# A change to a kernel

A Trainium2 kernel in raw Bass. Each change is traced through the code before it is run; then its result is given, and at the end why.

## The inputs

From the reference program:

~~~python
D_MODEL = 2048
BATCH = 1
SEQ = 256
DEPTH = 2
DEC_BATCH = 1
DEC_SEQ = 32
PAST_LEN = 256
CHUNK = 64
N_MIXERS = 2
N_LRU_LAYERS = (DEPTH + 1) // 2
N_POOL_LAYERS = DEPTH // 2
D_RNN = D_MODEL
LRU_HEADS = 8
LRU_BLOCK = D_RNN // LRU_HEADS
CONV_WIDTH = 4
LRU_C = 8.0
POOL_WINDOWS = (2, 4, 8, 16)
POOL_GROUPS = 4
POOL_GROUP_DIM = D_MODEL // POOL_GROUPS
POOL_STATE = max(POOL_WINDOWS) - 1
MOE_GROUPS = 4
MOE_EXPERTS_PER_GROUP = 4
N_EXPERTS = MOE_GROUPS * MOE_EXPERTS_PER_GROUP
MOE_TOP_K = 2
D_EXPERT = 512
DEEPNORM_ALPHA = (2.0 * DEPTH) ** 0.25
DEEPNORM_BETA = (8.0 * DEPTH) ** -0.25
LN_EPS = 1e-5
kernel_name = "hawk_pool_hmoe_stream_step"
F32 = jnp.float32
~~~

The reference program's inputs, by name, type and shape:

~~~text
x_prompt: float32 [1, 256, 2048]
x_sample: float32 [1, 32, 2048]
state_lru_h: float32 [1, 1, 2048]
state_lru_conv: float32 [1, 1, 3, 2048]
state_pool: float32 [1, 1, 15, 2048]
lru_w_in: float32 [1, 2048, 4096]
lru_conv_w: float32 [1, 4, 2048]
lru_conv_b: float32 [1, 2048]
lru_w_a: float32 [1, 8, 256, 256]
lru_b_a: float32 [1, 8, 256]
lru_w_x: float32 [1, 8, 256, 256]
lru_b_x: float32 [1, 8, 256]
lru_lambda: float32 [1, 2048]
lru_w_out: float32 [1, 2048, 2048]
pool_w: float32 [1, 4, 512, 512]
pool_scale: float32 [1, 2048]
ln_g: float32 [2, 2, 2048]
ln_b: float32 [2, 2, 2048]
moe_router_g_w: float32 [2, 2048, 4]
moe_router_g_b: float32 [2, 4]
moe_router_e_w: float32 [2, 2048, 16]
moe_router_e_b: float32 [2, 16]
moe_w_gate_up: float32 [2, 16, 2048, 1024]
moe_w_down: float32 [2, 16, 512, 2048]
~~~

## The kernel

This version passes the check below. Parts that the changes do not touch are left out, as marked.

~~~python
import numpy as np
import concourse.bass as bass
# ... lines 3 to 8 stand in the diff
AX = mybir.AxisListType
D = 2048
KD = D // 128
TP, TS = 256, 32
T = TP + TS
TILES = [(0, 128), (128, 128), (256, 32)]
HEADS = 8
CW = 4
TG = TP + TS + CW - 1
SEAM = TP + CW - 2
UX = TG + CW - 1
NG, NE = 4, 4
FE = 512
KF = FE // 128
# ... lines 23 to 28 stand in the diff
SLOT0 = 4
C_OUT = 3 * HEADS
# ... lines 31 to 41 stand in the diff
def dmas_of(n):
    return 2 if n < C_OUT and n % 3 == 2 else 1
def ready_at(n):
# ... lines 45 to 50 stand in the diff
    def start(self, i, per):
        self.i, self.per, self.n = i, per, 0
    def __call__(self, ins):
        self.n += 1
        ins.then_inc(self.sem, 1)
# ... lines 56 to 58 left out
def encoder_step(nc, A, O):
    ctx = ExitStack()
    with ctx:
        def sb(name, shape, dt=F32):
            return ctx.enter_context(nc.sbuf_tensor(name, shape, dt))
        def sem(name):
# ... lines 65 to 73 stand in the diff
        ident = sb("ident", [128, 128])
        ones = sb("ones", [128, 128])
        onesd = sb("onesd", [128, 128])
        before = sb("before", [128, 128])
        iota_i = sb("iota_i", [128, 128], I32)
# ... lines 79 to 85 stand in the diff
        half_bx = sb("half_bx", [128, KD])
# ... lines 87 to 100 left out
        gate4 = sb("gate4", [128, 3, 4])
# ... lines 102 to 110 left out
        slotno = sb("slotno", [128, 3, 1])
        route_f = sb("route_f", [128, 8])
        route_i = sb("route_i", [1, 2, 8], I32)
        ps = ctx.enter_context(nc.psum_tensor("ps", [128, 8, 512], F32))
        def carve(tensor, at, *shape):
            n = int(np.prod(shape))
            v = tensor[:, at:at + n]
# ... lines 118 to 148 stand in the diff
        lam_exp = sem("lam_exp")
        vself = sem("vself")
        tr_full = [sem(f"tr_full{i}") for i in range(4)]
# ... lines 152 to 164 left out
        var_ready = [sem(f"var_ready{i}") for i in range(4)]
# ... lines 166 to 172 stand in the diff
        ex_out = [sem(f"ex_out{i}") for i in two]
# ... lines 174 to 187 stand in the diff
        cst_done, cstT_full, cstT_ready = sem("cst_done"), sem("cstT_full"), sem("cstT_ready")
        pst_full, pst_copied = sem("pst_full"), sem("pst_copied")
        pext_ready, pool_diff = sem("pext_ready"), sem("pool_diff")
        out_st, out_y = sem("out_st"), sem("out_y")
# ... lines 192 to 198 left out
        def ring_at(n):
            return ring[:, slot_of(n), :]
        block = ctx.enter_context(nc.Block())
        @block.sync
        def _(eng):
# ... lines 204 to 207 left out
            def lru_head(h, hh, it):
                for j in range(3):
# ... lines 210 to 219 left out
                    else:
                        if it is not None:
                            need = eng.snap(it * 6 + (n - NSLOT + 1))
                            eng.wait_ge(chunks_done, need)
                        for a, w in enumerate((w_a, w_x)):
                            src = w[bass.ds(h * (256 * 256), 256 * 256)]\
                                .rearrange("(k p j) -> p k j", k=2, p=128)
                            eng.dma_start(dst[:, a * 512:(a + 1) * 512].rearrange("p (k j) -> p k j", k=2), src)\
                               .then_inc(ring_ready[slot_of(n)], 16)
# ... lines 229 to 234 left out
            for i in range(N_OUT):
                n = C_OUT + i
# ... lines 237 to 250 stand in the diff
                        n += 1
            extra = 0
            for l, base in enumerate((C_MOE0, C_MOE1)):
# ... lines 254 to 264 stand in the diff
                with eng.If(n_win > NG):
                    with eng.Fori(NG, n_win) as w:
# ... lines 267 to 270 left out
                if l == 0:
                    extra = eng.snap(n_win - NG)
# ... lines 273 to 279 left out
        def _(eng):
            eng.memset(ident[:, :], 0.0).then_inc(consts, 1)
            eng.memset(before[:, :], 1.0).then_inc(consts, 1)
            eng.memset(ones[:, :], 1.0).then_inc(consts, 1)
            eng.memset(onesd[:, :], 1.0 / D).then_inc(consts, 1)
            eng.wait_ge(consts, 4)
            eng.affine_select(out=ident[:, :], in_=ident[:, :], compare_op=ALU.not_equal, fill=1.0, base=0,
                              pattern=[[-1, 128]], channel_multiplier=1).then_inc(consts, 1)
# ... lines 288 to 299 stand in the diff
            rows(V_CW, A["lru_conv_w"].rearrange("l w (b p) -> (l w b) p", p=128))
            rows(V_CB, A["lru_conv_b"].rearrange("l (b p) -> (l b) p", p=128))
# ... lines 302 to 304 left out
            rows(V_LNG, A["ln_g"].rearrange("l j (b p) -> (l j b) p", p=128))
            rows(V_LNB, A["ln_b"].rearrange("l j (b p) -> (l j b) p", p=128))
# ... lines 307 to 320 stand in the diff
                        continue
                    i, q = n // 4, n % 4
                    t0, m = TILES[i]
                    eng.wait_ge(tr_full[which], n + 1)
# ... lines 325 to 327 left out
                    else:
# ... lines 329 to 344 stand in the diff
            eng.activation(mark[0:1, 31:32], tiny[0:1, 0:1], ACT.Copy).then_inc(ri_read, 1)
            with eng.Fori(0, HEADS // 2) as it:
                for hh in range(2):
                    h = it * 2 + hh
                    eng.wait_ge(chunks_done, it * 6 + (3 * hh + 1))
# ... lines 350 to 354 left out
                    eng.wait_ge(chunks_done, it * 6 + (3 * hh + 2))
                    eng.wait_ge(head_done, it * 2 + (hh + 1))
                    eng.activation(GS[:, :, 0:T], ps[:, 2:4, 0:T], ACT.Square).then_inc(gsq_ready, 1)
# ... lines 358 to 395 left out
            def moe(l):
# ... lines 397 to 402 left out
                if l == 0:
                    eng.wait_ge(cstT_full, 1)
                    eng.activation(cstT[:, :], ps[:, 2, 0:128], ACT.Copy).then_inc(cstT_ready, 1)
# ... lines 406 to 408 left out
                    for j, o in enumerate(dst):
                        eng.dma_start(o.rearrange("(b p) -> b p", p=128), cstT[j:128:8, :]).then_inc(out_st, 16)
# ... lines 411 to 432 stand in the diff
                if l == 0:
                    act_extra.append(eng.snap(n_win - NG))
            act_extra = []
# ... lines 436 to 449 stand in the diff
            layer_norm(3, 3)
            evacuate_x(3, False, range(12))
            eng.wait_ge(out_st, 160)
        @block.tensor
# ... lines 454 to 464 stand in the diff
                    t0, m = TILES[i]
                    if to_feature and q == 0:
                        eng.wait_ge(x_in[i], 16)
                    if n >= 4 and which in (0, 3):
                        eng.wait_ge((tr_act if n % 2 == 0 else tr_dve)[which], (n - 4) // 2 + 1)
                    elif n >= 4:
                        eng.wait_ge(tr_act[which], n - 3)
                    for b in range(4):
                        k = 4 * q + b
                        if to_feature:
                            last = nc.tensor.transpose(ps[:, 4 + n % 4, b * 128:b * 128 + m],
                                                       xtok[0:m, i, k * 128:(k + 1) * 128], ident[0:m, 0:m])
                        else:
# ... lines 478 to 495 stand in the diff
            with eng.Fori(0, HEADS // 2) as it:
                for hh in range(2):
                    for j in range(2):
                        n = 3 * hh + j
                        eng.wait_ge(ring_ready[slot_of(n)], it * (16 * dmas_of(n)) + ready_at(n))
                        if j == 1:
                            eng.wait_ge(gelu_done, it * 2 + (hh + 1))
                        wv = ring_at(n).rearrange("p (k c) -> p k c", c=256)
                        for b in range(2):
                            if j == 0:
                                eng.wait_ge(u_copied, it * 4 + (2 * hh + b + 1))
                            for k in range(KD):
                                last = mm(ps[:, 2 * j + b, 0:T], wv[:, k, b * 128:(b + 1) * 128], xT[:, k, :],
# ... lines 509 to 522 left out
            for i in range(N_OUT):
# ... lines 524 to 527 left out
                wv = ring_at(n).rearrange("p (k c) -> p k c", c=256)
                for b in range(2):
                    for k in range(KD):
                        last = mm(ps[:, (2 * i + b) % 6, 0:T], wv[:, k, b * 128:(b + 1) * 128], yT[:, k, :],
                                  start=(k == 0), stop=(k == KD - 1))
                last.then_inc(chunks_done, 1)
            def layer_norm(n):
                for k in range(KD):
                    eng.wait_ge(sq_ready[n], k + 1)
                    mm(ps[:, 6, 0:T], onesd[:, :], sq[:, k % 2, :], start=(k == 0), stop=(k == KD - 1))\
                        .then_inc(sq_used[n], 1)
# ... lines 539 to 544 stand in the diff
                    for k in range(KD):
                        if i == 0:
                            eng.wait_ge(x_ready[2 * l], k + 1)
                        last = mm(o, xT[:, k, t0:t0 + m], wrT[:, l, :, k], start=False, stop=(k == KD - 1))
                last.then_inc(lg_done[l], 1)
# ... lines 550 to 555 left out
                for j in range(3):
                    last = mm(ps[:, 1, 16:20], ones[:, :], Gh[:, j, :], start=(j == 0), stop=(j == 2))
                last.then_inc(cnt_done[l], 1)
                transpose_x(1 + l, False, range(4, 12))
                if l == 0:
                    eng.wait_ge(cst_done, 1)
# ... lines 562 to 632 stand in the diff
                    pe_extra.append(eng.snap(n_win - NG))
            pe_extra = []
            layer_norm(0)
# ... lines 636 to 649 stand in the diff
                eng.wait_ge(pool_diff, g + 1)
                eng.wait_ge(ring_ready[slot_of(n)], pe_extra[0] * 64 + ready_at(n))
                wv = ring_at(n)[:, 0:2048].rearrange("p (k j) -> p k j", k=4)
                if g >= 1:
                    eng.wait_ge(z_ready[2], 4 * g)
                for b in range(4):
                    for k in range(4):
# ... lines 657 to 663 stand in the diff
            eng.wait_ge(x_ready[3], KD)
            transpose_x(3, False)
        @block.vector
        def _(eng):
            V = nc.vector
            link = SelfOrder(eng, vself)
            TS_, TT_, STT = V.tensor_scalar, V.tensor_tensor, V.scalar_tensor_tensor
# ... lines 671 to 685 left out
            def signal(s, n=1):
                marks.append(0)
                c = len(marks)
                V.memset(mark[0:1, c:c + 1], 0.0).then_inc(s, n)
# ... lines 690 to 700 left out
            signal(uext_free, 1)
            signal(gelu_done, 1)
# ... lines 703 to 712 stand in the diff
            TS_(half_bx[:, :], prmT[:, V_BX * KD:(V_BX + 1) * KD], 0.5, None, ALU.mult)
# ... lines 714 to 803 left out
            def moe(l):
# ... lines 805 to 868 left out
                for x in range(MORE):
                    link(TS_(t4[:, :], mbase[:, :], float(x), None, ALU.is_le))
                    link(TT_(t4[:, :], t4[:, :], gidx[:, :], ALU.mult))
# ... lines 872 to 914 stand in the diff
                eng.wait_ge(zall[1 + 2 * l], 1)
# ... lines 916 to 924 stand in the diff
                    STT(z[:, k, :], ps[:, b, 0:T], prmT[:, c:c + 1], z[:, k, :], ALU.mult, ALU.add)\
# ... lines 926 to 931 left out
            eng.wait_ge(x_ready[1], KD)
            Ls = PW + TP
            for g in range(NG):
                win = 2 << g
# ... lines 936 to 942 stand in the diff
# ... lines 943 to 966 left out
_INS = ["x_prompt", "x_sample", "state_lru_h", "state_lru_conv", "state_pool", "lru_w_in", "lru_conv_w", "lru_conv_b",
        "lru_w_a", "lru_b_a", "lru_w_x", "lru_b_x", "lru_lambda", "lru_w_out", "pool_w", "pool_scale", "ln_g", "ln_b",
        "moe_router_g_w", "moe_router_g_b", "moe_router_e_w", "moe_router_e_b", "moe_w_gate_up", "moe_w_down"]
_OUTS = [("y_prompt", (1, TP, D)), ("y_sample", (1, TS, D)), ("lru_h_prompt", (1, 1, D)),
# ... lines 971 to 977 left out
    A = {name: nc.dram_tensor(f"in_{name}", arrays[f"in_{name}"].shape, F32, kind="ExternalInput").ap() for name in _INS}
    O = {name: nc.dram_tensor(f"out_{name}", shape, F32, kind="ExternalOutput").ap() for name, shape in _OUTS}
# ... lines 980 to 982 left out
~~~

## The check

Each version is built for the chip and then run in the instruction-level simulator with its race detector on. The run must end, and the outputs must be finite and agree with the reference within bounds. A version can fail by a data race, a semaphore race, a deadlock, NaN or inf, wrong values, a read of memory that it has not written, or a refusal by the build. The simulator fills memory that was never written with NaN and refuses most reads of bytes that still belong to an earlier tile. The race detector takes semaphore waits and drains, with what follows from them, as order. Queue order serves between TensorE's matmuls and transposes, except in the row-tile case below; on another engine it does not order a compute instruction's write after an earlier compute instruction's read, whatever the distance. It also counts as data races, when nothing orders them, two engines on one PSUM bank and 32-partition quadrant, reads included; two matmuls from different row tiles of one tiling mode into one bank and quadrant; and two Pool instructions in which different Q7 cores both read or both write the same 16 partitions, the cores being counted from each operand's start partition. A wait on an engine's compute instruction covers its earlier compute instructions. Most reads of SBUF or PSUM bytes last written under another tensor's name are refused, padding included.

## Change 1, to the kernel above

~~~diff
--- before.py
+++ after.py
@@ -3,6 +3,7 @@
 from concourse import mybir
 from contextlib import ExitStack
 F32 = mybir.dt.float32
+F32R = mybir.dt.float32r
 I32 = mybir.dt.int32
 ALU = mybir.AluOpType
 ACT = mybir.ActivationFunctionType
@@ -23,6 +24,7 @@
 W = 96
 MORE = T // (W + 1)
 PW = 15
+PT = TS + PW
 ALPHA = 4.0 ** 0.25
 EPS = 1e-5
 NSLOT, SLOT = 6, 4096
@@ -31,11 +33,19 @@
 N_OUT = 8
 C_MOE0 = C_OUT + N_OUT
 PER_WIN = 24
+DN_WIN = 8
 C_POOL = C_MOE0 + NG * PER_WIN
 C_MOE1 = C_POOL + NG
-GU_DONE = [4, 8, 14, 20]
-DN_DONE = [10, 16, 22, 24]
+DONE_MOE0 = C_MOE0
+DONE_POOL = DONE_MOE0 + NG * DN_WIN
+DONE_MOE1 = DONE_POOL + NG
+NPART, PART = 4, 512
+PARTS_CHUNK = SLOT // PART
+PARTS_GU = 4 * PARTS_CHUNK
+PARTS_WIN = NE * PARTS_GU
 WINDOW_ORDER = [("gu", 0), ("gu", 1), ("dn", 0), ("gu", 2), ("dn", 1), ("gu", 3), ("dn", 2), ("dn", 3)]
+KINDS = [kind for kind, e in WINDOW_ORDER for _ in range(4 if kind == "gu" else 2)]
+WINDOW_POS = {we: sum(4 if k == "gu" else 2 for k, _ in WINDOW_ORDER[:i]) for i, we in enumerate(WINDOW_ORDER)}
 V_CW, V_CB, V_BA, V_BX, V_LAM, V_LNG, V_LNB, V_SCALE, V_H0, V_CONV0 = 0, 4, 5, 6, 7, 8, 12, 16, 17, 18
 def slot_of(n):
     return (n + SLOT0) % NSLOT
@@ -45,6 +55,7 @@
     return 16 * sum(dmas_of(m) for m in range(n % NSLOT, n + 1, NSLOT))
 LRU_LINKS = 28
 MOE_LINKS = 5
+CREDIT = 16
 class SelfOrder:
     def __init__(self, eng, sem):
         self.eng, self.sem, self.n, self.i, self.per = eng, sem, 0, None, 0
@@ -65,9 +76,9 @@
             return ctx.enter_context(nc.semaphore(name))
         ring = sb("ring", [128, NSLOT, SLOT])
         xT = sb("xT", [128, KD, T])
-        z = sb("z", [128, KD, T])
+        z = xT
         xtok = sb("xtok", [128, 3, D])
-        arena = sb("arena", [128, 7616])
+        arena = sb("arena", [128, 4096])
         prmT = sb("prmT", [128, 24 * KD])
         wrT = sb("wrT", [128, 2, 20, KD])
         brow = sb("brow", [1, 2, 20])
@@ -79,7 +90,7 @@
         iota_f = sb("iota_f", [128, 128])
         valid = sb("valid", [128, 3, 1])
         rcount = sb("rcount", [128, 16])
-        poolpre = sb("poolpre", [128, KD, PW])
+        poolpre = sb("poolpre", [128, PW, KD])
         cst = sb("cst", [128, KD, 8])
         cstT = sb("cstT", [128, 128])
         half_ba = sb("half_ba", [128, KD])
@@ -118,31 +129,35 @@
             names = " ".join("abc"[:len(shape)])
             kw = {"abc"[i]: s for i, s in enumerate(shape[1:], 1)}
             return v.rearrange(f"p ({names}) -> p {names}", **kw) if len(shape) > 1 else v
-        xg = carve(arena, 0, KD, W)
-        osb = carve(arena, 1536, D)
-        act = [carve(arena, 3584 + 384 * i, KF, W) for i in range(2)]
-        th = carve(arena, 4352, KF * W)
-        P = carve(arena, 5120, 3, W)
-        S = carve(arena, 5408, T)
-        gbc = carve(arena, 5696, NE, W)
-        grep = arena[:, 6080:7616].rearrange("p (i e c) -> p i e c", i=3, e=NE)
+        whi = sb("whi", [128, NPART, PART], F32R)
+        wlo = sb("wlo", [128, NPART, PART], F32R)
+        xhi = sb("xhi", [128, KD, W], F32R)
+        xlo = sb("xlo", [128, KD, W], F32R)
+        osb = carve(arena, 0, D)
+        act = [carve(arena, 2048 + 384 * i, KF, W) for i in range(2)]
+        th = carve(arena, 2816, FE)
+        P = carve(arena, 3328, 3, W)
+        S = carve(arena, 3616, T)
+        gslot = carve(arena, 3904, NE)
         prow = carve(sq[:, :, :].rearrange("p a t -> p (a t)"), 0, 3, 128)
-        wrow = [(arena[0:16, l * 2560:l * 2560 + 512].rearrange("k (p g) -> k p g", g=4),
-                 arena[0:16, l * 2560 + 512:(l + 1) * 2560].rearrange("k (p g) -> k p g", g=16)) for l in range(2)]
-        pstrow = arena[0:PW, 5120:5120 + D]
-        prow_out = arena[0:PW, 0:2 * D].rearrange("r (s d) -> r s d", s=2)
-        zf = z[:, :, :].rearrange("p k t -> p (k t)")
-        UC, GG, GS, TR, TX, AA, TL = [carve(zf, i * 2 * TG, 2, TG) for i in range(7)]
+        xTf = xT[:, :, :].rearrange("p k t -> p (k t)")
+        wbase = [arena, xTf]
+        wrow = [(b[0:16, 0:512].rearrange("k (p g) -> k p g", g=4),
+                 b[0:16, 512:2560].rearrange("k (p g) -> k p g", g=16)) for b in wbase]
+        pstrow = arena[0:120, 2560:2816].rearrange("r (a p) -> r a p", a=2)
+        prow_out = arena[0:PT, 0:D]
+        UC, GG, GS, TR, TX, AA, TL = [carve(arena, i * 2 * TG, 2, TG) for i in range(7)]
         xtf = xtok[:, :, :].rearrange("p i d -> p (i d)")
         yT = carve(xtf, 0, KD, T)
         PX = PW + TP + PW + TS
         pext, pa, pb = [carve(xtf, i * 4 * PX, 4, PX) for i in range(3)]
         pdiff = [carve(xtf, 12 * PX + i * 4 * T, 4, T) for i in range(2)]
         x_in = [sem(f"x_in{i}") for i in range(3)]
-        prm_in, wr_in, pst_in = sem("prm_in"), sem("wr_in"), sem("pst_in")
+        prm_in, wr_in, pst_in, brow_in = sem("prm_in"), sem("wr_in"), sem("pst_in"), sem("brow_in")
         consts = sem("consts")
         ring_ready = [sem(f"ring_ready{i}") for i in range(NSLOT)]
         chunks_done = sem("chunks_done")
+        hi_ready, lo_ready, parts_used = sem("hi_ready"), sem("lo_ready"), sem("parts_used")
         init_tr = sem("init_tr")
         init_cp = sem("init_cp")
         derived = sem("derived")
@@ -166,7 +181,7 @@
         std_ready = [sem(f"std_ready{i}") for i in range(4)]
         norm_q = [sem(f"norm_q{i}") for i in range(4)]
         x_ready = [sem(f"x_ready{i}") for i in range(4)]
-        ax_ready = [sem(f"ax_ready{i}") for i in range(3)]
+        ax_ready = [sem(f"ax_ready{i}") for i in range(2)]
         two = range(2)
         lg_done = [sem(f"lg_done{i}") for i in two]
         ex_in = [sem(f"ex_in{i}") for i in two]
@@ -174,14 +189,13 @@
         oh_ready = [sem(f"oh_ready{i}") for i in two]
         cnt_done = [sem(f"cnt_done{i}") for i in two]
         route_ready = [sem(f"route_ready{i}") for i in two]
-        grep_ready = [sem(f"grep_ready{i}") for i in two]
         P_ready = [sem(f"P_ready{i}") for i in two]
         aux_full = [sem(f"aux_full{i}") for i in two]
         aux_act = [sem(f"aux_act{i}") for i in two]
         aux_dve = [sem(f"aux_dve{i}") for i in two]
         th_ready = [sem(f"th_ready{i}") for i in two]
-        gu_free = [sem(f"gu_free{i}") for i in two]
-        act_ready = [sem(f"act_ready{i}") for i in two]
+        gated = [sem(f"gated{i}") for i in two]
+        xhi_ready = [sem(f"xhi_ready{i}") for i in two]
         o_act = [sem(f"o_act{i}") for i in two]
         o_dve = [sem(f"o_dve{i}") for i in two]
         vmoe = [sem(f"vmoe{i}") for i in two]
@@ -237,14 +251,28 @@
                 eng.wait_ge(chunks_done, n - NSLOT + 1)
                 eng.dma_start(ring_at(n).rearrange("p (k c) -> p k c", c=256), w_out[:, :, i * 256:(i + 1) * 256])\
                    .then_inc(ring_ready[slot_of(n)], 16)
-            def window_loads(l, group, seq, base):
+            def window_loads(l, group, seq, base, first=False):
+                def snap(v):
+                    return v if isinstance(v, int) else eng.snap(v)
                 n = base
+                done = DONE_MOE0 if l == 0 else DONE_MOE1
                 for kind, e in WINDOW_ORDER:
                     for c in range(4 if kind == "gu" else 2):
                         w, per_expert, k = (gu_w[l], D * 2 * FE, 4) if kind == "gu" else (dn_w[l], FE * D, 2)
-                        at = eng.snap(group * (NE * per_expert) + (e * per_expert + c * 128 * SLOT))
-                        need = eng.snap(seq * PER_WIN + (n - NSLOT + 1))
-                        eng.wait_ge(chunks_done, need)
+                        at = snap(group * (NE * per_expert) + (e * per_expert + c * 128 * SLOT))
+                        p = n - base
+                        last = (p - NSLOT) % PER_WIN
+                        before_w = 0 if p >= NSLOT else 1
+                        upto = KINDS[:last + 1]
+                        dn_need = snap(seq * DN_WIN + (done + upto.count("dn") - before_w * DN_WIN))
+                        lo_need = snap(seq * PARTS_WIN + (l * NG * PARTS_WIN + CREDIT + PARTS_CHUNK *
+                                           (upto.count("gu") - before_w * KINDS.count("gu"))))
+                        if first and before_w:
+                            eng.wait_ge(chunks_done, snap(seq * DN_WIN + (done - NSLOT + 1 + p)))
+                        elif KINDS[last] == "dn":
+                            eng.wait_ge(chunks_done, dn_need)
+                        else:
+                            eng.wait_ge(lo_ready, lo_need)
                         src = w[bass.ds(at, 128 * SLOT)].rearrange("(k p f) -> p k f", k=k, p=128)
                         dst = ring_at(n).rearrange("p (k f) -> p k f", k=k)
                         eng.dma_start(dst, src).then_inc(ring_ready[slot_of(n)], 16)
@@ -254,11 +282,16 @@
                 if l == 1:
                     for g in range(NG):
                         n = C_POOL + g
-                        need = eng.snap(extra * PER_WIN + (n - NSLOT + 1))
-                        eng.wait_ge(chunks_done, need)
+                        if g < 2:
+                            lo_need = eng.snap(extra * PARTS_WIN + (CREDIT + NG * PARTS_WIN - (1 - g) * PARTS_CHUNK))
+                            eng.wait_ge(lo_ready, lo_need)
+                        else:
+                            need = eng.snap(extra * DN_WIN + (DONE_POOL - 4 + (g - 1)))
+                            eng.wait_ge(chunks_done, need)
                         eng.dma_start(ring_at(n)[:, 0:2048].rearrange("p (k j) -> p k j", k=4), pool_w[g])\
                            .then_inc(ring_ready[slot_of(n)], 16)
-                with eng.Fori(0, NG) as w:
+                window_loads(l, 0, extra, base, first=True)
+                with eng.Fori(1, NG) as w:
                     window_loads(l, eng.snap(w + 0), eng.snap(w + extra), base)
                 eng.wait_ge(route_ready[l], 1)
                 n_win = eng.value_load(route_i[0:1, l, 0:1], min_val=NG, max_val=NG + MORE)
@@ -288,12 +321,20 @@
             eng.affine_select(out=before[:, :], in_=before[:, :], compare_op=ALU.is_gt, fill=0.0, base=0,
                               pattern=[[1, 128]], channel_multiplier=-1).then_inc(consts, 1)
             eng.iota(iota_i[:, :], pattern=[[1, 128]], base=0, channel_multiplier=0).then_inc(consts, 1)
-            for n in range(3):
+            for l in two:
+                eng.wait_ge(tr_full[1 + l], 12)
                 for k in range(KD):
-                    eng.wait_ge(x_ready[n], k + 1)
-                    eng.tensor_scalar(z[:, k, :], xT[:, k, :], ALPHA, None, ALU.mult).then_inc(ax_ready[n], 1)
+                    eng.tensor_scalar(xT[:, k, :], xT[:, k, :], ALPHA, None, ALU.mult).then_inc(ax_ready[l], 1)
         @block.scalar
         def _(eng):
+            for l in two:
+                eng.dma_start(wbase[l][0:16, 0:512],
+                              A["moe_router_g_w"][l].rearrange("(k p) g -> k (p g)", p=128)).then_inc(wr_in, 16)
+                eng.dma_start(wbase[l][0:16, 512:2560],
+                              A["moe_router_e_w"][l].rearrange("(k p) g -> k (p g)", p=128)).then_inc(wr_in, 16)
+            prows = A["state_pool"][0, 0].rearrange("r (k p) -> (r k) p", p=128)
+            for a in range(2):
+                eng.dma_start(pstrow[:, a, :], prows[a * 120:(a + 1) * 120, :]).then_inc(pst_in, 16)
             def rows(v, src):
                 r0, q = (v % 8) * KD, v // 8
                 eng.dma_start(prow[r0:r0 + src.shape[0], q, :], src).then_inc(prm_in, 16)
@@ -307,14 +348,6 @@
             rows(V_SCALE, A["pool_scale"].rearrange("l (b p) -> (l b) p", p=128))
             rows(V_H0, A["state_lru_h"].rearrange("l n (b p) -> (l n b) p", p=128))
             rows(V_CONV0, A["state_lru_conv"].rearrange("l n w (b p) -> (l n w b) p", p=128))
-            for l in two:
-                eng.dma_start(arena[0:16, l * 2560:l * 2560 + 512],
-                              A["moe_router_g_w"][l].rearrange("(k p) g -> k (p g)", p=128)).then_inc(wr_in, 16)
-                eng.dma_start(arena[0:16, l * 2560 + 512:(l + 1) * 2560],
-                              A["moe_router_e_w"][l].rearrange("(k p) g -> k (p g)", p=128)).then_inc(wr_in, 16)
-                eng.dma_start(brow[0:1, l, 0:4], A["moe_router_g_b"][l:l + 1, :]).then_inc(wr_in, 16)
-                eng.dma_start(brow[0:1, l, 4:20], A["moe_router_e_b"][l:l + 1, :]).then_inc(wr_in, 16)
-            eng.dma_start(pstrow, A["state_pool"][0, 0]).then_inc(pst_in, 16)
             def evacuate_x(which, to_feature, part):
                 for n in part:
                     if n % 2 and which in (0, 3):
@@ -329,16 +362,19 @@
                         o = xtok[0:m, i, q * 512:(q + 1) * 512]
                         s = ps[0:m, 4 + n % 4, :]
                     eng.activation(o, s, ACT.Copy).then_inc(tr_act[which], 1)
-            eng.wait_ge(init_tr, 1)
+            for l in two:
+                eng.dma_start(brow[0:1, l, 0:4], A["moe_router_g_b"][l:l + 1, :]).then_inc(brow_in, 16)
+                eng.dma_start(brow[0:1, l, 4:20], A["moe_router_e_b"][l:l + 1, :]).then_inc(brow_in, 16)
+            for l in two:
+                eng.wait_ge(init_tr, 1 + l)
+                eng.activation(wrT[:, l, :, :].rearrange("p j k -> p (j k)"), ps[:, 1 + l, 0:320], ACT.Copy)\
+                   .then_inc(init_cp, 1)
+            eng.wait_ge(init_tr, 3)
+            eng.activation(poolpre[:, :, :].rearrange("p r k -> p (r k)"), ps[:, 3, 0:KD * PW], ACT.Copy)\
+               .then_inc(init_cp, 1)
+            eng.wait_ge(init_tr, 4)
             eng.activation(prmT[:, 0:336], ps[:, 0, 0:336], ACT.Copy).then_inc(init_cp, 1)
             evacuate_x(0, True, range(12))
-            for l in two:
-                eng.wait_ge(init_tr, 2 + l)
-                eng.activation(wrT[:, l, :, :].rearrange("p j k -> p (j k)"), ps[:, 1 + l, 0:320], ACT.Copy)\
-                   .then_inc(init_cp, 1)
-            eng.wait_ge(init_tr, 4)
-            eng.activation(poolpre[:, :, :].rearrange("p k r -> p (k r)"), ps[:, 3, 0:KD * PW], ACT.Copy)\
-               .then_inc(init_cp, 1)
             eng.wait_ge(derived, 1)
             eng.activation(sp[1][:, :], sp[0][:, :], ACT.Exp, scale=-1.0).then_inc(lam_exp, 1)
             eng.activation(mark[0:1, 30:31], tiny[0:1, 0:1], ACT.Copy).then_inc(u_copied, 2)
@@ -411,22 +447,40 @@
                 eng.wait_ge(route_ready[l], 1)
                 n_win = eng.value_load(route_i[0:1, l, 0:1], min_val=NG, max_val=NG + MORE)
                 base = C_MOE0 if l == 0 else C_MOE1
+                done = DONE_MOE0 if l == 0 else DONE_MOE1
                 with eng.Fori(0, n_win) as w:
                     seq = w if l == 0 else w + act_extra[0]
-                    eng.wait_ge(aux_full[l], w * 22 + 1)
+                    def high_parts(e, part):
+                        n0 = base + WINDOW_POS["gu", e]
+                        for q in part:
+                            n, at = n0 + q // PARTS_CHUNK, q % PARTS_CHUNK
+                            if at == 0:
+                                eng.wait_ge(ring_ready[slot_of(n)], seq * 64 + ready_at(n))
+                            eng.wait_ge(parts_used, seq * PARTS_WIN + ((l * NG + 0) * PARTS_WIN + e * PARTS_GU + q + 1))
+                            eng.activation(whi[:, q % NPART, :], ring_at(n)[:, at * PART:(at + 1) * PART], ACT.Copy)\
+                               .then_inc(hi_ready, 1)
+                    def transposed(e):
+                        eng.wait_ge(aux_full[l], w * 26 + (7 + e))
+                        eng.activation(act[e % 2][:, :, :].rearrange("p f w -> p (f w)"), ps[:, 6 + e % 2, 0:KF * W],
+                                       ACT.Copy).then_inc(aux_act[l], 1)
+                    high_parts(0, range(NPART))
+                    eng.wait_ge(aux_full[l], w * 26 + 1)
                     eng.activation(S[0:W, :], ps[0:W, 6, 0:T], ACT.Copy).then_inc(aux_act[l], 1)
-                    eng.wait_ge(aux_full[l], w * 22 + 2)
-                    eng.activation(gbc[:, :, :], ps[:, 7, 0:NE * W].rearrange("p (e w) -> p e w", e=NE), ACT.Copy,
-                                   scale=0.5).then_inc(aux_act[l], 1)
+                    eng.wait_ge(aux_full[l], w * 26 + 2)
+                    eng.activation(gslot[0:W, :], ps[0:W, 7, 0:NE], ACT.Copy, scale=0.5).then_inc(aux_act[l], 1)
                     for q in range(4):
-                        eng.wait_ge(aux_full[l], w * 22 + (3 + q))
-                        eng.activation(xg[:, 4 * q:4 * q + 4, :],
+                        eng.wait_ge(aux_full[l], w * 26 + (3 + q))
+                        eng.activation(xhi[:, 4 * q:4 * q + 4, :],
                                        ps[:, 6 + q % 2, 0:4 * W].rearrange("p (k w) -> p k w", k=4), ACT.Copy)\
-                           .then_inc(aux_act[l], 1)
+                           .then_inc(xhi_ready[l], 1)
                     for e in range(NE):
-                        eng.wait_ge(chunks_done, seq * PER_WIN + (base + GU_DONE[e]))
-                        eng.activation(th[:, :], ps[:, 0, 0:KF * W], ACT.Tanh, scale=0.5).then_inc(th_ready[l], 1)
-                    eng.wait_ge(chunks_done, seq * PER_WIN + (base + DN_DONE[3]))
+                        high_parts(e, range(NPART if e == 0 else 0, PARTS_GU))
+                        if e >= 1:
+                            transposed(e - 1)
+                        eng.wait_ge(parts_used, seq * PARTS_WIN + (l * NG * PARTS_WIN + NPART + (e + 1) * PARTS_GU))
+                        eng.activation(th[0:W, :], ps[0:W, 0, :], ACT.Tanh, scale=0.5).then_inc(th_ready[l], 1)
+                    transposed(3)
+                    eng.wait_ge(chunks_done, seq * DN_WIN + (done + DN_WIN))
                     for b in range(2):
                         last = eng.activation(osb[0:W, b * 512:(b + 1) * 512], ps[0:W, 2 + b, :], ACT.Copy)
                     last.then_inc(o_act[l], 1)
@@ -436,14 +490,13 @@
             layer_norm(0, 0)
             moe(0)
             layer_norm(1, 1)
-            for n in range(8):
-                s, q = n // 4, n % 4
-                eng.wait_ge(pst_full, n + 1)
-                eng.activation(prow_out[:, s, q * 512:(q + 1) * 512], ps[0:PW, 4 + n % 4, :], ACT.Copy)\
+            for q in range(4):
+                eng.wait_ge(pst_full, q + 1)
+                eng.activation(prow_out[:, q * 512:(q + 1) * 512], ps[0:PT, 4 + q, :], ACT.Copy)\
                    .then_inc(pst_copied, 1)
-            eng.wait_ge(pst_copied, 8)
-            eng.dma_start(O["pool_prompt"][0, 0], prow_out[:, 0, :]).then_inc(out_st, 16)
-            eng.dma_start(O["pool_sample"][0, 0], prow_out[:, 1, :]).then_inc(out_st, 16)
+            eng.wait_ge(pst_copied, 4)
+            eng.dma_start(O["pool_prompt"][0, 0], prow_out[0:PW, :]).then_inc(out_st, 16)
+            eng.dma_start(O["pool_sample"][0, 0], prow_out[TS:PT, :]).then_inc(out_st, 16)
             layer_norm(2, 2)
             eng.wait_ge(out_st, 160)
             moe(1)
@@ -454,11 +507,6 @@
         def _(eng):
             mm = nc.tensor.matmul
             eng.wait_ge(consts, 7)
-            eng.wait_ge(prm_in, 160)
-            for q in range(3):
-                r = 128 if q < 2 else 80
-                last = nc.tensor.transpose(ps[:, 0, q * 128:q * 128 + r], prow[0:r, q, :], ident[0:r, 0:r])
-            last.then_inc(init_tr, 1)
             def transpose_x(which, to_feature, part=range(12)):
                 for n in part:
                     i, q = n // 4, n % 4
@@ -478,18 +526,22 @@
                             last = nc.tensor.transpose(ps[0:m, 4 + n % 4, b * 128:(b + 1) * 128],
                                                        xT[:, k, t0:t0 + m], ident[:, :])
                     last.then_inc(tr_full[which], 1)
-            transpose_x(0, True)
-            eng.wait_ge(wr_in, 128)
+            eng.wait_ge(wr_in, 64)
             for l in two:
                 for j in range(20):
                     src = wrow[l][0][:, :, j] if j < 4 else wrow[l][1][:, :, j - 4]
                     last = nc.tensor.transpose(ps[:, 1 + l, j * 16:(j + 1) * 16], src, ident[0:16, 0:16])
                 last.then_inc(init_tr, 1)
-            eng.wait_ge(pst_in, 16)
-            for k in range(KD):
-                last = nc.tensor.transpose(ps[:, 3, k * PW:(k + 1) * PW], pstrow[:, k * 128:(k + 1) * 128],
-                                           ident[0:PW, 0:PW])
+            eng.wait_ge(pst_in, 32)
+            for a in range(2):
+                last = nc.tensor.transpose(ps[:, 3, a * 120:(a + 1) * 120], pstrow[:, a, :], ident[0:120, 0:120])
             last.then_inc(init_tr, 1)
+            eng.wait_ge(prm_in, 160)
+            for q in range(3):
+                r = 128 if q < 2 else 80
+                last = nc.tensor.transpose(ps[:, 0, q * 128:q * 128 + r], prow[0:r, q, :], ident[0:r, 0:r])
+            last.then_inc(init_tr, 1)
+            transpose_x(0, True)
             eng.wait_ge(tr_act[0], 6)
             eng.wait_ge(tr_dve[0], 6)
             eng.wait_ge(init_cp, 4)
@@ -539,6 +591,8 @@
                 eng.wait_ge(zsum_ready[n], 1)
                 mm(ps[:, 7, 0:T], onesd[:, :], zsum[:, :], start=True, stop=True).then_inc(stat_done[n], 1)
             def moe(l):
+                if l == 0:
+                    eng.wait_ge(brow_in, 64)
                 for i, (t0, m) in enumerate(TILES):
                     o = ps[0:m, 0, i * 32:i * 32 + 20]
                     mm(o, ones[0:1, 0:m], brow[0:1, l, :], start=True, stop=False)
@@ -562,71 +616,90 @@
                     nc.tensor.transpose(ps[:, 2, 0:128], cst[:, :, :].rearrange("p b j -> p (b j)"), ident[:, :])\
                         .then_inc(cstT_full, 1)
                 base = C_MOE0 if l == 0 else C_MOE1
-                eng.wait_ge(grep_ready[l], 1)
                 eng.wait_ge(tr_act[1 + l], 12)
                 eng.wait_ge(route_ready[l], 1)
                 n_win = eng.value_load(route_i[0:1, l, 0:1], min_val=NG, max_val=NG + MORE)
                 with eng.Fori(0, n_win) as w:
                     seq = w if l == 0 else w + pe_extra[0]
+                    def gate_up(e, chunks):
+                        if chunks[0] == 0:
+                            eng.wait_ge(gated[l], w * 4 + (e + 1))
+                        for c in chunks:
+                            if e == 0:
+                                eng.wait_ge(aux_dve[l], w * 20 + (3 + c))
+                            for q in range(c * PARTS_CHUNK, (c + 1) * PARTS_CHUNK):
+                                k, half, buf = q // 2, q % 2, q % NPART
+                                eng.wait_ge(lo_ready, seq * PARTS_WIN + (l * NG * PARTS_WIN + CREDIT + e * PARTS_GU + q + 1))
+                                o = ps[0:W, half, :]
+                                mm(o, xhi[:, k, :], whi[:, buf, :], start=(k == 0), stop=False)
+                                mm(o, xlo[:, k, :], whi[:, buf, :], start=False, stop=False)
+                                mm(o, xhi[:, k, :], wlo[:, buf, :], start=False, stop=(k == KD - 1))\
+                                    .then_inc(parts_used, 1)
+                    def transpose_act(e):
+                        eng.wait_ge(gated[l], w * 4 + (e + 2))
+                        if e < 2:
+                            eng.wait_ge(aux_dve[l], w * 20 + (5 + e))
+                        else:
+                            eng.wait_ge(aux_act[l], w * 6 + (1 + e))
+                        for f in range(KF):
+                            last = nc.tensor.transpose(ps[:, 6 + e % 2, f * W:(f + 1) * W],
+                                                       th[0:W, f * 128:(f + 1) * 128], ident[0:W, 0:W])
+                        last.then_inc(aux_full[l], 1)
+                    def down(e, chunks):
+                        if chunks[0] == 0:
+                            eng.wait_ge(aux_act[l], w * 6 + (3 + e))
+                            if e == 0:
+                                eng.wait_ge(o_act[l], w + 1)
+                                eng.wait_ge(o_dve[l], w + 1)
+                        for c in chunks:
+                            n = base + WINDOW_POS["dn", e] + c
+                            eng.wait_ge(ring_ready[slot_of(n)], seq * 64 + ready_at(n))
+                            wv = ring_at(n).rearrange("p (k f) -> p k f", k=2)
+                            for kk in range(2):
+                                for j in range(4):
+                                    last = mm(ps[0:W, 2 + j, :], act[e % 2][:, 2 * c + kk, :],
+                                              wv[:, kk, j * 512:(j + 1) * 512],
+                                              start=(e == 0 and c == 0 and kk == 0),
+                                              stop=(e == 3 and c == 1 and kk == 1))
+                            last.then_inc(chunks_done, 1)
                     eng.wait_ge(P_ready[l], w + 1)
-                    eng.wait_ge(aux_dve[l], w * 16 + 1)
+                    eng.wait_ge(aux_dve[l], w * 20 + 1)
                     for i, (t0, m) in enumerate(TILES):
                         last = nc.tensor.transpose(ps[0:W, 6, t0:t0 + m], P[0:m, i, :], ident[0:m, 0:m])
                     last.then_inc(aux_full[l], 1)
-                    eng.wait_ge(aux_dve[l], w * 16 + 2)
-                    for e in range(NE):
-                        for i in range(3):
-                            last = mm(ps[:, 7, e * W:(e + 1) * W], grep[:, i, e, :], P[:, i, :],
-                                      start=(i == 0), stop=(i == 2))
+                    eng.wait_ge(aux_dve[l], w * 20 + 2)
+                    for i in range(3):
+                        last = mm(ps[0:W, 7, 0:NE], P[:, i, :], gate4[:, i, :], start=(i == 0), stop=(i == 2))
                     last.then_inc(aux_full[l], 1)
                     for q in range(4):
-                        eng.wait_ge(aux_act[l], w * 6 + (1 + q))
+                        if q < 2:
+                            eng.wait_ge(aux_act[l], w * 6 + (1 + q))
+                        else:
+                            eng.wait_ge(aux_dve[l], w * 20 + (1 + q))
                         for b in range(4):
                             k = 4 * q + b
                             for i in range(3):
                                 last = mm(ps[:, 6 + q % 2, b * W:(b + 1) * W], xtok[:, i, k * 128:(k + 1) * 128],
                                           P[:, i, :], start=(i == 0), stop=(i == 2))
                         last.then_inc(aux_full[l], 1)
-                    n = base
-                    for kind, e in WINDOW_ORDER:
-                        if kind == "gu":
-                            eng.wait_ge(gu_free[l], w * 4 + (e + 1))
-                            for c in range(4):
-                                if e == 0:
-                                    eng.wait_ge(aux_act[l], w * 6 + (3 + c))
-                                eng.wait_ge(ring_ready[slot_of(n)], seq * 64 + ready_at(n))
-                                wv = ring_at(n).rearrange("p (k f) -> p k f", k=4)
-                                for f in range(8):
-                                    for kk in range(4):
-                                        last = mm(ps[:, f // 4, (f % 4) * W:(f % 4 + 1) * W],
-                                                  wv[:, kk, f * 128:(f + 1) * 128], xg[:, 4 * c + kk, :],
-                                                  start=(c == 0 and kk == 0 and f % 4 == 0),
-                                                  stop=(c == 3 and kk == 3), skip_group_check=True)
-                                last.then_inc(chunks_done, 1)
-                                n += 1
-                        else:
-                            eng.wait_ge(act_ready[l], w * 4 + (e + 1))
-                            if e == 0:
-                                eng.wait_ge(o_act[l], w + 1)
-                                eng.wait_ge(o_dve[l], w + 1)
-                            for c in range(2):
-                                eng.wait_ge(ring_ready[slot_of(n)], seq * 64 + ready_at(n))
-                                wv = ring_at(n).rearrange("p (k f) -> p k f", k=2)
-                                for kk in range(2):
-                                    for j in range(4):
-                                        last = mm(ps[0:W, 2 + j, :], act[e % 2][:, 2 * c + kk, :],
-                                                  wv[:, kk, j * 512:(j + 1) * 512],
-                                                  start=(e == 0 and c == 0 and kk == 0),
-                                                  stop=(e == 3 and c == 1 and kk == 1))
-                                last.then_inc(chunks_done, 1)
-                                n += 1
+                    gate_up(0, range(4))
+                    for e in range(3):
+                        gate_up(e + 1, range(3))
+                        transpose_act(e)
+                        gate_up(e + 1, range(3, 4))
+                        if e < 2:
+                            down(e, range(2))
+                    down(2, range(1))
+                    transpose_act(3)
+                    down(2, range(1, 2))
+                    down(3, range(2))
                     eng.wait_ge(o_act[l], w + 2)
                     eng.wait_ge(o_dve[l], w + 2)
                     for j in range(KD):
                         if j < 2:
                             eng.wait_ge(aux_act[l], w * 6 + (5 + j))
                         else:
-                            eng.wait_ge(aux_dve[l], w * 16 + (j + 1))
+                            eng.wait_ge(aux_dve[l], w * 20 + (5 + j))
                         mm(ps[:, 6 + j % 2, 0:T], osb[0:W, j * 128:(j + 1) * 128], S[0:W, :], start=True, stop=True)\
                             .then_inc(aux_full[l], 1)
                 if l == 0:
@@ -636,14 +709,10 @@
             moe(0)
             layer_norm(1)
             eng.wait_ge(x_ready[1], KD)
-            for n in range(8):
-                s, q = n // 4, n % 4
-                t0 = (TP if s == 0 else T) - PW
-                if n >= 4:
-                    eng.wait_ge(pst_copied, n - 3)
+            for q in range(4):
                 for b in range(4):
-                    last = nc.tensor.transpose(ps[0:PW, 4 + n % 4, b * 128:(b + 1) * 128],
-                                               xT[:, 4 * q + b, t0:t0 + PW], ident[:, :])
+                    last = nc.tensor.transpose(ps[0:PT, 4 + q, b * 128:(b + 1) * 128], xT[:, 4 * q + b, T - PT:T],
+                                               ident[:, :])
                 last.then_inc(pst_full, 1)
             for g in range(NG):
                 n = C_POOL + g
@@ -657,7 +726,7 @@
                         last = mm(ps[:, b, 0:T], wv[:, k, b * 128:(b + 1) * 128], pdiff[g % 2][:, k, :],
                                   start=(k == 0), stop=(k == 3))
                 last.then_inc(chunks_done, 1)
-            eng.wait_ge(pst_copied, 8)
+            eng.wait_ge(pst_copied, 4)
             layer_norm(2)
             moe(1)
             layer_norm(3)
@@ -703,10 +772,12 @@
             signal(head_done, 1)
             for l in two:
                 signal(aux_dve[l], 2)
-                signal(gu_free[l], 1)
+                signal(gated[l], 1)
                 signal(o_act[l], 1)
                 signal(o_dve[l], 1)
-            eng.wait_ge(init_cp, 1)
+            signal(lo_ready, CREDIT)
+            signal(parts_used, NPART)
+            eng.wait_ge(init_cp, 4)
             lam = prmT[:, V_LAM * KD:(V_LAM + 1) * KD]
             STT(sp[0][:, :], lam, -1.0, lam, ALU.mult, ALU.max).then_inc(derived, 1)
             TS_(half_ba[:, :], prmT[:, V_BA * KD:(V_BA + 1) * KD], 0.5, None, ALU.mult)
@@ -872,43 +943,49 @@
                     link(STT(t4[:, :], more[:, :], float(x), t4[:, :], ALU.is_gt, ALU.mult))
                     link(V.tensor_reduce(route_f[:, 1 + x:2 + x], t4[:, :], AX.X, ALU.add))
                 V.tensor_copy(route_i[0:1, l, :], route_f[0:1, :]).then_inc(route_ready[l], 1)
-                for i in range(3):
-                    for e in range(NE):
-                        ins = TS_(grep[:, i, e, :], ones[:, :], gate4[:, i, e:e + 1], None, ALU.mult)
-                ins.then_inc(grep_ready[l], 1)
-                eng.wait_ge(ax_ready[2 * l], KD)
+                def one_hot():
+                    for i in range(3):
+                        ins = TS_(P[:, i, :], iota_f[:, 0:W], slotno[:, i, :], None, ALU.is_equal)
+                    return ins.then_inc(P_ready[l], 1)
+                one_hot()
+                eng.wait_ge(ax_ready[l], KD)
                 eng.wait_ge(route_ready[l], 1)
                 n_win = eng.value_load(route_i[0:1, l, 0:1], min_val=NG, max_val=NG + MORE)
                 base = C_MOE0 if l == 0 else C_MOE1
+                done = DONE_MOE0 if l == 0 else DONE_MOE1
                 with eng.Fori(0, n_win) as w:
                     seq = w if l == 0 else w + dve_extra[0]
                     lk = SelfOrder(eng, vmoe[l])
                     lk.start(w, MOE_LINKS)
-                    eng.wait_ge(chunks_done, seq * PER_WIN + (base - PER_WIN + 1))
-                    for i in range(3):
-                        ins = TS_(P[:, i, :], iota_f[:, 0:W], slotno[:, i, :], None, ALU.is_equal)
-                    ins.then_inc(P_ready[l], 1)
-                    eng.wait_ge(P_ready[l], w + 1)
-                    lk(TS_(slotno[:, :, :], slotno[:, :, :], -float(W), None, ALU.add))
+                    def low_parts(e, part):
+                        n0 = base + WINDOW_POS["gu", e]
+                        for q in part:
+                            n, at = n0 + q // PARTS_CHUNK, q % PARTS_CHUNK
+                            eng.wait_ge(hi_ready, seq * PARTS_WIN + (l * NG * PARTS_WIN + e * PARTS_GU + q + 1))
+                            TT_(wlo[:, q % NPART, :], ring_at(n)[:, at * PART:(at + 1) * PART],
+                                whi[:, q % NPART, :].bitcast(F32), ALU.subtract).then_inc(lo_ready, 1)
+                    low_parts(0, range(NPART))
+                    for q in range(4):
+                        eng.wait_ge(xhi_ready[l], w * 4 + (q + 1))
+                        TT_(xlo[:, 4 * q:4 * q + 4, :], ps[:, 6 + q % 2, 0:4 * W].rearrange("p (k w) -> p k w", k=4),
+                            xhi[:, 4 * q:4 * q + 4, :].bitcast(F32), ALU.subtract).then_inc(aux_dve[l], 1)
                     for e in range(NE):
+                        low_parts(e, range(NPART if e == 0 else 0, PARTS_GU))
                         eng.wait_ge(th_ready[l], w * 4 + (e + 1))
-                        prev = DN_DONE[e - 2] if e >= 2 else DN_DONE[e + 2] - PER_WIN
-                        eng.wait_ge(chunks_done, seq * PER_WIN + (base + prev))
-                        a = act[e % 2]
-                        af = a.rearrange("p f w -> p (f w)")
-                        lk(STT(af, th[:, :], 1.0, ps[:, 0, 0:KF * W], ALU.add, ALU.mult))
-                        TT_(af, af, ps[:, 1, 0:KF * W], ALU.mult).then_inc(gu_free[l], 1)
-                        eng.wait_ge(gu_free[l], w * 4 + (e + 2))
+                        lk(STT(th[0:W, :], th[0:W, :], 1.0, ps[0:W, 0, :], ALU.add, ALU.mult))
                         if e == 0:
                             eng.wait_ge(aux_act[l], w * 6 + 2)
-                        TT_(a, a,
-                            gbc[:, e, :].unsqueeze(1).to_broadcast([128, KF, W]), ALU.mult).then_inc(act_ready[l], 1)
-                    eng.wait_ge(chunks_done, seq * PER_WIN + (base + DN_DONE[3]))
+                        STT(th[0:W, :], th[0:W, :], gslot[0:W, e:e + 1], ps[0:W, 1, :], ALU.mult, ALU.mult)\
+                            .then_inc(gated[l], 1)
+                    lk(TS_(slotno[:, :, :], slotno[:, :, :], -float(W), None, ALU.add))
+                    one_hot()
+                    eng.wait_ge(P_ready[l], w + 2)
+                    eng.wait_ge(chunks_done, seq * DN_WIN + (done + DN_WIN))
                     for b in range(2, 4):
                         ins = V.tensor_copy(osb[0:W, b * 512:(b + 1) * 512], ps[0:W, 2 + b, :])
                     ins.then_inc(o_dve[l], 1)
                     for j in range(KD):
-                        eng.wait_ge(aux_full[l], w * 22 + (7 + j))
+                        eng.wait_ge(aux_full[l], w * 26 + (11 + j))
                         TT_(z[:, j, :], z[:, j, :], ps[:, 6 + j % 2, 0:T], ALU.add).then_inc(aux_dve[l], 1)
                     lk.check()
                 signal(zall[1 + 2 * l], 1)
@@ -916,9 +993,9 @@
                 if l == 0:
                     dve_extra.append(eng.snap(n_win - NG))
             def pool_add(g, extra):
-                if g == 0:
-                    eng.wait_ge(ax_ready[1], KD)
-                eng.wait_ge(chunks_done, extra * PER_WIN + (C_POOL + g + 1))
+                eng.wait_ge(pst_full, g + 1)
+                link(TS_(z[:, 4 * g:4 * g + 4, :], xT[:, 4 * g:4 * g + 4, :], ALPHA, None, ALU.mult))
+                eng.wait_ge(chunks_done, extra * DN_WIN + (DONE_POOL + g + 1))
                 for b in range(4):
                     k = 4 * g + b
                     c = V_SCALE * KD + k
@@ -936,7 +1013,7 @@
                 blk = slice(4 * g, 4 * g + 4)
                 V.memset(pext[:, :, 0:PW], 0.0)
                 V.tensor_copy(pext[:, :, PW:Ls], xT[:, blk, 0:TP])
-                V.tensor_copy(pext[:, :, Ls:Ls + PW], poolpre[:, blk, :])
+                V.tensor_copy(pext[:, :, Ls:Ls + PW], poolpre[:, :, blk].rearrange("p r k -> p k r"))
                 link(V.tensor_copy(pext[:, :, Ls + PW:PX], xT[:, blk, TP:T]))
                 src = pext
                 for j in range(g + 1):
~~~

### Trace

**Step 1. Hunks, in order.**
- Constants: F32R, PT=47, DN_WIN=8, DONE_*, NPART/PART (4 × 512), KINDS, WINDOW_POS, CREDIT=16.
- Buffers: z becomes xT. The arena shrinks to 4096. whi/wlo and xhi/xlo are F32R. wrow[1] lives in xT. UC..TL move to the arena. poolpre is reordered.
- Semaphores: hi_ready, lo_ready, parts_used, gated, xhi_ready and brow_in are added. grep_ready, gu_free and act_ready go.
- Sync: ring-slot reuse is keyed on chunks_done (down chunks) or lo_ready (gate-up chunks).
- GpSimd: scales xT in place after the transposes.
- ScalarE: init order, high parts, transposed act.
- TensorE: init order, three F32R products per part, act transposes, pool-state transposes.
- VectorE: low parts, gating in th, early one_hot, pool_add scaling.

**Step 2. Space and carving.** The old z plus arena took 18432+30464=48896 B. The new arena, whi/wlo and xhi/xlo take 16384+16384+12288=45056 B, so the total falls. UC..TL end at 7·582=4074. osb ends at 2048, act at 2816, th at 3328, P at 3616, S at 3904, gslot at 3908. All are under 4096.

**Step 3. Init.** TensorE increments init_tr for wr l=0, wr l=1, pst, prm, and ScalarE waits 1, 2, 3, 4 in that order. Counts: wr_in 4·16=64, pst_in 32, brow_in 64. Could the x evacuation overwrite router rows held in xT? It waits `tr_full`, signalled after the router transposes on TensorE, so no. Could UC writes hit wrow[0] or pstrow? VectorE and TensorE both wait init_cp 4. VectorE's wait cannot block x evacuation for ever, because ScalarE makes all four copies before evacuating. poolpre column a·120+i equals r·16+k, matching [PW, KD]; the read swaps back to k, r.

**Step 4. z = xT.** Does GpSimd scale before the last unscaled read? `tr_full[1 + l]` ≥ 12 follows the router matmuls and every transpose on TensorE, and VectorE waits ax_ready[l] before adding. In the pool, `pst_full` ≥ g+1 covers transposes of blocks 4g..4g+3, and the link orders the scale before the adds. pext of g is copied from xT under a link beforehand; the exact place of the pool_add call is left out. The LRU residual and the norm body are left out too. The old ax_ready[0] came from x_ready[0], after the first norm, so the LRU sum never depended on it.

**Step 5. Ring reuse.** KINDS: 0–7 gu, 8–9 dn, 10–13 gu, 14–15 dn, 16–19 gu, 20–23 dn.
- First window, l=0, p=0: chunks_done ≥ 32−5=27, the old value. p=6: last=0, lo_ready ≥ 16+8, chunk 0 split.
- p=14: last=8, chunks_done ≥ 33, the first down chunk.
- Window 1, p=0: last=18, 128+16+8(15−16)=136, i.e. 120 parts, which is 15 chunks. p=2: 8+32+5−8=37, dn2 c0.
- Pool g=0: 504 parts; g=2: 61, dn2 c0 of the fourth window. g=3: 62.
- l=1, p=0: 63 (plus 8·extra), dn3 c0; p=5: 68, pool g=3.

A lo_ready increment means VectorE finished reading the ring, and it waited hi_ready, so ScalarE had finished as well. TensorE no longer reads gate-up chunks in the ring.

**Step 6. Part buffers.** parts_used starts at 4. Part p waits for p+1, so parts 0..p−4 are consumed before whi is overwritten. VectorE follows hi_ready, so wlo is free as well. TensorE waits CREDIT+p+1. Layer 1 adds 4·128, and seq carries the extras. Part q maps to k=q//2 and half=q%2: a chunk is 4 rows of 1024, hence 8 parts. Banks 0 and 1 each start once, at k=0. Only TensorE increments parts_used after the seed, and only after VectorE's later lo_ready.

**Step 7. Aux banks 6 and 7.** aux_full per window: 1+1+4+4+16=26; VectorE waits 11+j. aux_act: 1+1+4=6. aux_dve: 4+16=20 on a seed of 2.
- Window w, bank 6: wait 20w+1 is add j=14 of the window before.
- TensorE's xtok matmuls for q=2 wait 20w+3, the low copy of q=0. Does ScalarE read a bank beside VectorE? xlo waits xhi_ready for that q, and ScalarE returns to the bank only after TensorE refills it behind aux_dve.
- transpose_act(0) waits 20w+5, (1) 20w+6, (2) aux_act 6w+3, (3) 6w+4. Output j=0 waits 6w+5; j=2 waits 20w+7, add j=0.

**Step 8. Is there a circular wait?** ScalarE must issue all 32 high parts of e+1 before transposed(e), while TensorE's down(e) needs that copy. TensorE finishes gate_up(e+1, 3) before down(e), so parts drain. The act transpose needs gated(e), issued before low_parts(e+1). At the end, down(2, c0) needs transposed(2), which precedes tanh(3). tanh(3) needs only finished parts, then gating, transpose_act(3), transposed(3), down(3). DMA p=14 needs dn0, consumed before gate_up(2). No cycle appears.

**Step 9. th, act, P, slotno.** Does tanh(e+1) overwrite th before its transpose? transposed(e) waits for that aux_full first. act[0] for e=2 waits aux_full 26w+9, issued after down(0). Slotno is changed with no direct P_ready wait; th_ready descends through ScalarE from TensorE's `P_ready[l], w + 1`, so the reads are over. The new one_hot comes after TensorE's P reads, and `P_ready[l], w + 2` orders the next slotno update. lk calls: 4+1=5, MOE_LINKS. TensorE reads gate4 after P_ready, which is later than its writers on VectorE.

**Step 10. Arithmetic and operands.** th becomes (tanh+1)·g, then times 0.5·gate and up: the same product. Slots on partitions make gslot a [96,1] scalar. Omitting only low×low loses a second-order term. Both matmul operands are F32R, outputs are 512 columns, one bank. VectorE takes one PSUM input at most, and SBUF pairs start at partition 0. The Trainium skill does not say what rounding an F32R output gets; each side is written by a compute engine with that dtype.

**Step 11. Pool state.** Tokens 241..287 give rows 0..14 for the prompt and 32..46 for the sample, as the two DMAs take. Banks 4–7 are used once each. prow_out overlaps osb, and ScalarE waits out_st 160 before moe(1), on which VectorE's osb writes depend.

**Step 12. Weighing.** No fault was found. The riskiest access is the in-place scaling of xT, closed by `eng.wait_ge(tr_full[1 + l], 12)` and by pst_full in the pool. Remaining doubt lies in the unprinted norm and LRU lines under aliasing, and in the builder's F32R rules. The forecast is a pass.

Verdict before the run: it passes the check (chance of passing: 79 in 100).

### Result

The version passed the check.

## Why change 1 passed

A near version failed with a data race:

~~~text
RaceCondition: Single-core race (core 0)
WRITE(xT) without proper synchronization with prior op READ(xT) which is PE instruction #3205, but this WRITE is only synchronized with PE instructions through #3204.
Prior Instruction I-4725 :  PE Matmult wait:S[x_ready1]>=16 out=[dt.float32@ps_set+2048:[[4096, 47], [1, 128]]] in=[dt.float32@ident_set:[[128, 128], [1, 128]], dt.float32@xT_set+241:[[4608, 128], [1, 47]]] start_tensor_calc=True stop_tensor_calc=True is_transpose=True tile_size=(128, 64) tile_position=(0, 0) 
[cut]
~~~

From that version to this one (the hunks that bear on the fault; 3 others are left out):

~~~diff
--- before.py
+++ after.py
@@ -989,4 +994,5 @@
                     dve_extra.append(eng.snap(n_win - NG))
             def pool_add(g, extra):
+                eng.wait_ge(pst_full, g + 1)
                 link(TS_(z[:, 4 * g:4 * g + 4, :], xT[:, 4 * g:4 * g + 4, :], ALPHA, None, ALU.mult))
                 eng.wait_ge(chunks_done, extra * DN_WIN + (DONE_POOL + g + 1))
~~~

The riskiest point is in-place scaling in the pool layer, because `z = xT`. TensorE transposes the last 47 tokens of xT for the pool state, from `xT[:, 4 * q + b, T - PT:T]`. VectorE meanwhile rewrites the same blocks with `link(TS_(z[:, 4 * g:4 * g + 4, :], xT[:, 4 * g:4 * g + 4, :], ALPHA, None, ALU.mult))`. In `pool_add`, `eng.wait_ge(pst_full, g + 1)` puts the four transposes of block group g first. The `chunks_done` wait stands after the scale, so it cannot guard that scale.

The near version lacked exactly this wait. Its message names a PE read at `xT_set+241`, 47 columns wide, into `ps_set+2048`. That is token 288−47=241 of k=0, written to bank 4 (2048/512), so q=0, b=0. The writer is not printed; it is likely the scale in `pool_add(0, ...)`. Read and write both follow `x_ready[1]`, and neither followed the other. The message gives the rule: a write needs synchronization with the prior read, and this one reached PE only through #3204. The full count 16 of `x_ready1` is where the transposes begin.

In the MoE layers, `eng.wait_ge(tr_full[1 + l], 12)` gives GpSimd's scaling the same protection. The near diff's three other hunks are not printed; the printed one adds the wait that the message's read calls for.

The trace in hindsight. The forecast was right. Step 4 decided it: it asked whether scaling could precede the last unscaled read and closed the pool case with `pst_full` ≥ g+1, the line whose absence gave the near version's race. Step 12 again named this in-place scaling as the riskiest access. The ring counts (27, 24, 33, 136, 37, 504 parts, 61, 62, 63, 68), the 26, 6 and 20 increments per window, and the space sums of 48896 and 45056 bytes all recount.

The place of the `pool_add` call, the LRU residual and the norm body are left out, as the trace said. The pass settles these for the simulator, along with the builder's acceptance of the F32R operands; it does not settle F32R rounding on a chip.

To carry over. When a separate accumulator is folded into the tensor it scales, list every other engine that still reads the unscaled values, and check that a completion wait covering each read stands before the scaling write rather than after it.
